# A change to a kernel

A Trainium2 kernel in raw Bass. Each change is traced through the code before it is run; then its result is given, and at the end why.

## The inputs

From the reference program:

~~~python
D_MODEL = 1024
BATCH = 1
SEQ = 512
DEPTH = 2
CHUNK = 64
N_MIXERS = 4
GROUP_WIDTH = D_MODEL // N_MIXERS
MIX_WIDTH = N_MIXERS * GROUP_WIDTH
GM_HEADS = 4
GM_HEAD_DIM = GROUP_WIDTH // GM_HEADS
GM_BLOCK = 128
MLA_HEADS = 4
MLA_NOPE_DIM = 64
MLA_ROPE_DIM = 32
MLA_QK_DIM = MLA_NOPE_DIM + MLA_ROPE_DIM
MLA_V_DIM = GROUP_WIDTH // MLA_HEADS
MLA_Q_RANK = 192
MLA_KV_RANK = 128
ROPE_THETA = 10000.0
ATTN_BLOCK = 128
S5_GROUP = 16
S5_GROUPS = GROUP_WIDTH // S5_GROUP
S5_STATE = 64
S5_DT_MIN = 1e-3
S5_DT_MAX = 1e-1
HG_HEADS = 4
HG_DK = GROUP_WIDTH // HG_HEADS
HG_DV = GROUP_WIDTH // HG_HEADS
D_FF = 2816
CONV_W = 3
DN_ALPHA = (2 * DEPTH) ** 0.25
DN_BETA = (8 * DEPTH) ** -0.25
ADA_SCALE = 0.25
IN_SIZES = (GROUP_WIDTH, GROUP_WIDTH, MLA_Q_RANK, MLA_KV_RANK, MLA_ROPE_DIM,
            GROUP_WIDTH, GROUP_WIDTH, GROUP_WIDTH, GROUP_WIDTH, GROUP_WIDTH)
IN_COLS = sum(IN_SIZES)
IN_SPLITS = tuple(sum(IN_SIZES[:i + 1]) for i in range(len(IN_SIZES) - 1))
~~~

The reference program's inputs, by name, type and shape:

~~~text
x: float32 [1, 512, 1024]
c: float32 [1, 1024]
ln_in_g: float32 [1024]
ln_in_b: float32 [1024]
hg_lb_logits: float32 [2, 256]
w_ada: float32 [2, 1024, 6144]
b_ada: float32 [2, 6144]
w_in: float32 [2, 1024, 2144]
gm_ln_g: float32 [2, 256]
gm_ln_b: float32 [2, 256]
gm_ws: float32 [2, 4, 128, 128]
gm_bs: float32 [2, 4, 128]
mla_q_norm: float32 [2, 192]
mla_kv_norm: float32 [2, 128]
mla_w_uq: float32 [2, 192, 384]
mla_w_ukv: float32 [2, 128, 512]
s5_a_re: float32 [2, 16, 64]
s5_a_im: float32 [2, 16, 64]
s5_b_re: float32 [2, 16, 64, 16]
s5_b_im: float32 [2, 16, 64, 16]
s5_c_re: float32 [2, 16, 16, 64]
s5_c_im: float32 [2, 16, 16, 64]
s5_d: float32 [2, 256]
s5_log_step: float32 [2, 16]
s5_w_glu: float32 [2, 256, 256]
s5_b_glu: float32 [2, 256]
hg_norm_g: float32 [2, 256]
merge_g: float32 [2, 1024]
w_out: float32 [2, 1024, 1024]
ln1_g: float32 [2, 1024]
ln1_b: float32 [2, 1024]
w_up: float32 [2, 1024, 5632]
conv_w: float32 [2, 3, 5632]
conv_b: float32 [2, 5632]
w_down: float32 [2, 2816, 1024]
ln2_g: float32 [2, 1024]
ln2_b: float32 [2, 1024]
~~~

## The kernel

This version passes the check below. Parts that the changes do not touch are left out, as marked.

~~~python
from contextlib import ExitStack
# ... lines 2 to 7 stand in the diff
AX_X = mybir.AxisListType.X
P = 128
D = 1024
T = 512
L = 2
KD = D // P
NB = T // P
CHUNK = 64
NCH = T // CHUNK
# ... lines 17 to 25 left out
ST = 8
# ... lines 27 to 63 stand in the diff
      ("s5_cre", ST * 16), ("s5_cim", ST * 16), ("s5_sre", ST), ("s5_sim", ST), ("s5_sls", ST),
      ("s5_d", CT), ("w_glu", CT * GW), ("b_glu", CT), ("hg_lb", CT * L), ("hg_sel", CT * L), ("hg_g", CT),
# ... lines 66 to 72 stand in the diff
        at[name] = (o, n)
        o += n
    return at, o
# ... lines 76 to 96 stand in the diff
        g2p = sb("g2p", [P, KD])
# ... lines 98 to 104 stand in the diff
            a = taken[0] if at is None else at
            if at is None:
                taken[0] += n
            assert a + n <= SCRATCH, a + n
            return scr[:, a:a + n]
        def tiles(ap, n, w=T):
            return ap.rearrange("p (n w) -> p n w", w=w)
# ... lines 112 to 131 left out
        s50 = taken[0]
# ... lines 133 to 140 left out
        qe = tiles(carve(CT * T, s50 + 3 * CT * T), CT)
        pp = tiles(carve(2 * T, s50 + 8 * T), 2)
# ... lines 143 to 160 stand in the diff
                   "s5_y", "s5_gelu", "s5_glu", "s5_gate", "s5_done"),
            **sems("hg_f", "hg_lnf", "hg_b", "hg_arg", "hg_exp", "hg_ke", "hg_ktr", "hg_ktok", "hg_u", "hg_s", "hg_zero",
                   "hg_larg", "hg_lexp", "hg_lqk", "hg_lmm", "hg_lcp", "hg_omm", "hg_osq", "hg_done"),
            **sems("r_sq", "r_stat", "r_var", "r_sd", "r_diag", "r_bcast", "r_used"),
            **sems("q_mm", "q_out", "k_mm", "k_out", "v_mm", "v_out", "sc_mm", "sc_max", "sc_exp", "sc_norm", "pt_mm", "pt_out",
# ... lines 166 to 171 stand in the diff
            return pa[:, o + a:o + (w if n is None else a + n)]
# ... lines 173 to 175 left out
        def c_f(name, a=0, n=None):
            o, w = CF_AT[name]
            return cf[:, o + a:o + (w if n is None else a + n)]
        ident = c_f("ident")
        ones = c_f("ones")
# ... lines 181 to 187 left out
        def wait_apart(eng, s, value):
            eng.wait_ge(s, value)
            carry[eng]()
        class Chain:
            def __init__(self, eng, s, per_layer):
                self.eng, self.s, self.per, self.l, self.n, self.base = eng, s, per_layer, 0, 0, 0
            def post(self, ins):
                self.n += 1
                ins.then_inc(self.s, 1)
                return ins
            def settle(self):
                self.eng.wait_ge(self.s, self.l * self.per + (self.base + self.n))
# ... lines 200 to 206 left out
            def close(self, ins):
                assert self.per > self.n, self.n
# ... lines 209 to 240 stand in the diff
            sp.wait_ge(S["out_done"], 16)
        @block.tensor
        def _(pe):
            mm = nc.tensor.matmul
            carry[pe] = lambda: mm(banks[7][:, 63:64], ones, ones[:, 0:1], start=True, stop=True)
# ... lines 246 to 252 stand in the diff
                    for k in range(nk):
# ... lines 254 to 285 stand in the diff
                        pe.wait_ge(S["proj_out"], l * NPROJ + U1 + 1)
                    else:
                        pe.wait_ge(S["s5_pin"], l * ST + t)
# ... lines 289 to 301 left out
                for j in range(NPROJ):
# ... lines 303 to 323 left out
                    else:
                        for k in range(KD):
                            last = mm(bank[:, :], w[:, k, :], hm[:, k, :], start=(k == 0), stop=(k == KD - 1))
# ... lines 327 to 337 stand in the diff
                        s5_c(j - 6)
                pe.wait_ge(S["s5_gelu"], l * CT + CT)
                pe.wait_ge(S["proj_out"], l * NPROJ + NPROJ)
# ... lines 341 to 407 left out
                row_stats(qe[:, 0:1, :], 1, P, 76, ones[:, 0:1]).then_inc(S["r_stat"], 1)
                pe.wait_ge(S["r_diag"], l * 7 + 3)
                for r in range(2):
                    last = mm(banks[2 + r][:, :], ones, dg[:, r, :], start=True, stop=True)
                last.then_inc(S["r_bcast"], 1)
                pe.wait_ge(S["r_used"], l * 2 + 1)
                wq = p_a("w_uq").rearrange("p (k h m) -> p k h m", k=2, m=QK)
                ws = p_a("w_uqs").rearrange("p (k h m) -> p k h m", k=2, m=ROPE)
                for h in range(HEADS):
                    if h == 0:
# ... lines 418 to 486 left out
                for g in range(4):
                    last = row_stats(hm[:, 2 * g:2 * g + 2, :], 2, P, 96 + NB * g, ones[:, 0:1])
                last.then_inc(S["r_stat"], 1)
# ... lines 490 to 535 stand in the diff
            carry[v] = lambda: V.memset(idle_col(), 0.0)
            ch = Chain(v, S["dve_chain"], 1024)
            def norm(n):
                v.wait_ge(S["ln_stat"], n)
                mean, sq, var, rstd, mr = (st[:, 4 * i:4 * i + 4] for i in range(5))
                ch.post(V.tensor_scalar(mean, banks[7][:, 64:68], 1.0 / D, None, ALU.mult))
                ch.link(V.tensor_scalar(sq, banks[7][:, 68:72], 1.0 / D, 1e-5, ALU.mult, ALU.add))
                ch.link(V.tensor_tensor(var, mean, mean, ALU.mult))
                ch.link(V.tensor_tensor(var, sq, var, ALU.subtract))
                V.tensor_scalar(var, var, 1e-5, None, ALU.max).then_inc(S["ln_var"], 1)
                v.wait_ge(S["ln_sd"], n)
                ch.link(V.reciprocal(rstd, var))
                ch.link(V.tensor_tensor(mr, mean, rstd, ALU.mult))
                for b in range(NB):
                    ch.post(V.tensor_scalar(dg[:, 0, b * P:(b + 1) * P], ident, rstd[:, b:b + 1], None, ALU.mult))
                for b in range(NB):
                    ins = V.tensor_scalar(dg[:, 1, b * P:(b + 1) * P], ident, mr[:, b:b + 1], None, ALU.mult)
                ins.then_inc(S["ln_diag"], 1)
                v.wait_ge(S["ln_bcast"], n)
                for k in range(KD):
                    ch.post(V.tensor_tensor(xa[:, k, :], xa[:, k, :], banks[0][:, :], ALU.mult))
# ... lines 557 to 562 stand in the diff
                    .then_inc(S["r_var"], 1)
                v.wait_ge(S["r_sd"], n_sd)
                ch.link(V.reciprocal(st[:, dst:dst + width], st[:, dst:dst + width]))
            def diagonals(r, cols, last_inc):
                for b in range(NB):
                    ins = V.tensor_scalar(dg[:, r, b * P:(b + 1) * P], ident, st[:, cols[b]:cols[b] + 1], None, ALU.mult)
                if last_inc:
                    ins.then_inc(S["r_diag"], 1)
# ... lines 571 to 577 stand in the diff
            V.memset(small[:, 91:92], 0.0).then_inc(S["layer_done"], 1)
            with v.Fori(0, L) as l:
                ch.layer(l)
                v.wait_ge(S["ln_x"], (2 * l + 1) * KD)
                v.wait_ge(S["para_in"], 16 * l + 16)
                W = lambda i: sp_[:, i * P:(i + 1) * P]
# ... lines 584 to 628 left out
                        ch.post(V.tensor_scalar(bd[:, r, :, 64 * g:64 * g + 64], src, c_f("pair", g, 1), None, ALU.mult))
                for r, nm in ((0, "s5_cre"), (1, "s5_cim")):
                    src = p_a(nm).rearrange("p (s n) -> p s n", n=16)
# ... lines 632 to 640 left out
                for j in range(L):
                    ins = V.tensor_tensor(small[:, 46 + 2 * j:48 + 2 * j], lg[:, :, j], small[:, 44:46], ALU.subtract)
                ins.then_inc(S["s5_par"], 1)
# ... lines 644 to 646 left out
                ch.link(V.tensor_tensor(small[:, 52:54], small[:, 48:50], small[:, 50:52], ALU.mult))
# ... lines 648 to 655 stand in the diff
                    v.wait_ge(S["s5_b"], l * ST + t + 1)
                    v.wait_ge(S["s5_tab"], l * ST + t + 1)
                    if t:
                        v.wait_ge(S["s5_bp"], l * ST + t)
# ... lines 660 to 677 left out
                def s5_skip(c):
# ... lines 679 to 694 stand in the diff
                                ALU.mult).then_inc(S["ln_par"], 1)
                v.wait_ge(S["proj_out"], l * NPROJ + F1 + 1)
# ... lines 697 to 702 left out
                for c in range(CT):
                    ins = V.tensor_scalar(bc[:, c, :], bc[:, c, :], 2.0 ** -63, None, ALU.max)
# ... lines 705 to 863 left out
                for c in range(CT):
                    for b in range(NB):
                        cols = slice(b * P, (b + 1) * P)
# ... lines 867 to 869 left out
                for c in range(CT):
                    ins = V.tensor_tensor(ym[:, c, :], ym[:, c, :], kc[:, c, :], ALU.mult)
                    ins.then_inc(S["gm_done"], 1)
                rows_rstd(l * 3 + 3, l * 3 + 3, 96, 16, 1.0 / GW, 1e-6, 24)
                for g in range(4):
                    if g >= 2:
                        v.wait_ge(S["r_bcast"], l * 9 + 5 + g - 1)
                    diagonals(g % 2, [24 + 4 * g + b for b in range(NB)], True)
# ... lines 878 to 899 stand in the diff
                        m = i * 4 + r
                        v.wait_ge(S["up_tap"], l * (2 * KF) + i * 4 + r + 1)
                        dst, bank = cv[:, r, :], banks[2 + r]
                        V.scalar_tensor_tensor(dst[:, 1:T], bank[:, 0:T - 1], pb[:, bass.ds(m * 3 + (o + 1), 1)],
                                               dst[:, 1:T], ALU.mult, ALU.add).then_inc(S["up_mid"], 1)
                        v.wait_ge(S["up_mid"], l * (2 * KF) + i * 4 + (r + 1))
                        V.scalar_tensor_tensor(dst[:, 2:T], bank[:, 0:T - 2], pb[:, bass.ds(m * 3 + o, 1)],
                                               dst[:, 2:T], ALU.mult, ALU.add).then_inc(S["up_conv"], 1)
                        if r % 2:
# ... lines 909 to 917 stand in the diff
                ch.close(V.memset(idle_col(), 0.0))
        @block.scalar
        def _(a):
# ... lines 921 to 931 stand in the diff
                for k in range(KD):
                    a.wait_ge(S["ln_normed"], (n - 1) * KD + (k + 1))
# ... lines 934 to 942 stand in the diff
                a.wait_ge(S["para_in"], 16 * l + 16)
                A(W(0), p_a("s5_ls"), ACT.Exp)
                A(small[:, 24:32], p_a("s5_sls"), ACT.Exp).then_inc(S["s5_ang"], 1)
# ... lines 946 to 1046 left out
                a.wait_ge(S["gm_done"], l * CT + CT)
                A(hm[:, 0, :], ym[:, 0, :], ACT.Square)
# ... lines 1049 to 1056 stand in the diff
                        m = i * 4 + r
                        a.wait_ge(S["up_h"], l * KF + i * 2 + (r // 2 + 1))
                        wait_apart(a, S["up_mm"], l * (2 * KF) + i * 4 + r + 1)
                        A(cv[:, r, :], banks[2 + r][:, :], ACT.Identity, scale=pb[:, bass.ds(m * 3 + (o + 2), 1)],
                          bias=pb[:, bass.ds(m + ob, 1)]).then_inc(S["up_tap"], 1)
# ... lines 1062 to 1068 stand in the diff
            G = nc.gpsimd
            carry[g] = lambda: G.tensor_tensor(idle_col(), c_f("half_pi"), c_f("half_pi"), ALU.add)
            g.wait_ge(S["const_in"], 16)
# ... lines 1072 to 1079 left out
            with g.Fori(0, L) as l:
# ... lines 1081 to 1102 left out
                for t in range(ST + 1):
                    if t < ST:
                        add_in(t)
                    if t:
# ... lines 1107 to 1113 stand in the diff
    import concourse.bacc as _bacc
    from concourse.bass_utils import run_bass_kernel_spmd as _run
    a = {k: np.asarray(v) for k, v in inputs.items()}
    def cols(v):
        return np.swapaxes(v.reshape(*v.shape[:-1], -1, P), -1, -2)
    def chunks(w, nk=KD):
        n = w.shape[2] // P
        return w.reshape(L, nk, P, n, P).transpose(0, 3, 2, 1, 4)
# ... lines 1122 to 1125 left out
    krs = np.concatenate([kr[:, :, ROPE // 2:], kr[:, :, :ROPE // 2]], 2)
# ... lines 1127 to 1133 stand in the diff
        return out
# ... lines 1135 to 1167 left out
    pack = lambda names: np.concatenate([par[n].reshape(L, P, w) for n, w in names], 2)
# ... lines 1169 to 1176 left out
    const = {
        "rope_c": rc, "rope_s": rs, "iota": np.tile(t, (P, 1)), "reset": np.tile(t % CHUNK != 0, (P, 1)),
        "ident": np.eye(P), "ones": np.ones((P, P)), "head": head, "nhead": 0.0 - head,
        "pair": np.stack([(p // 16) % 2 == g for g in range(2)], 1), "half_pi": np.full((P, 1), 1.5707963),
        "mask_q": np.tile(p < CHUNK, (P, 1)), "mask_k": np.tile(np.where(p >= CHUNK, NEG, 0.0), (P, 1)),
    }
    s_, t_ = p[:, None], p[None, :]
# ... lines 1184 to 1195 stand in the diff
    for n, v in arrays.items():
# ... lines 1197 to 1200 left out
        args.append(nc.dram_tensor(f"in_{n}", v.shape, mybir.dt.from_np(v.dtype), kind="ExternalInput").ap())
    args.append(nc.dram_tensor("out_0", (P, KD, T), F32, kind="ExternalOutput").ap())
# ... lines 1203 to 1206 left out
~~~

## The check

Each version is built for the chip and then run in the instruction-level simulator with its race detector on. The run must end, and the outputs must be finite and agree with the reference within bounds. A version can fail by a data race, a semaphore race, a deadlock, NaN or inf, wrong values, a read of memory that it has not written, or a refusal by the build. The simulator fills memory that was never written with NaN and refuses most reads of bytes that still belong to an earlier tile. The race detector takes semaphore waits and drains, with what follows from them, as order. Queue order serves between TensorE's matmuls and transposes, except in the row-tile case below; on another engine it does not order a compute instruction's write after an earlier compute instruction's read, whatever the distance. It also counts as data races, when nothing orders them, two engines on one PSUM bank and 32-partition quadrant, reads included; two matmuls from different row tiles of one tiling mode into one bank and quadrant; and two Pool instructions in which different Q7 cores both read or both write the same 16 partitions, the cores being counted from each operand's start partition. A wait on an engine's compute instruction covers its earlier compute instructions. Most reads of SBUF or PSUM bytes last written under another tensor's name are refused, padding included.

## Change 1, to the kernel above

~~~diff
--- before.py
+++ after.py
@@ -2,6 +2,7 @@
 import concourse.bass as bass
 from concourse import mybir
 F32 = mybir.dt.float32
+F32R = mybir.dt.float32r
 I32 = mybir.dt.int32
 ALU = mybir.AluOpType
 ACT = mybir.ActivationFunctionType
@@ -27,37 +28,37 @@
 DFF = 2816
 KF = DFF // P
 NP2 = KF // 2
-DK = KF // 2
 ALPHA = (2 * L) ** 0.25
 SCALE = float(QK) ** -0.5
 LEVELS = [32, 16, 8, 4, 2, 1]
 NEG = -1.0e30
 MAGIC = 12582912.0
 TWO_PI = 6.283185
-MOD_A, MOD_B, MOD_C = 16, 24, 8
 (U0, U1, F0, F1, Q0, Q1, I0, I1, G0, G1, CKV, CQ0, CQ1, AV0, AV1, AU0, AU1) = range(17)
 NPROJ = 17
-def chunk_order():
-    order = [("ada", j) for j in range(MOD_A)]
-    b = MOD_A
-    for j in range(NPROJ):
-        order.append(("win", j))
-        for _ in range(2 if j < MOD_B - NPROJ else 1):
-            order.append(("ada", b))
-            b += 1
-    order += [("out", m) for m in range(KD)]
-    order += [("ada", b + m) for m in range(MOD_C)]
-    order += [("up", m) for m in range(2 * KF)]
-    order += [("down", m) for m in range(2 * KD)]
-    return order
-ORDER = chunk_order()
+ORDER = [("win", j) for j in range(NPROJ)] + [("out", m) for m in range(KD)] + \
+    [("up", m) for m in range(2 * KF)] + [("down", k) for k in range(KF)]
 POS = {c: n for n, c in enumerate(ORDER)}
 RING = 4
+SLOT = KD * P
 NCHUNK = len(ORDER)
 NVIRT = -(-NCHUNK // RING) * RING
 SLOT_TOTAL = [len(range(s, NCHUNK, RING)) for s in range(RING)]
-SCRATCH = 26000
-SLOT = DK * P
+FIRST_OUT, FIRST_UP, FIRST_DOWN = POS[("out", 0)], POS[("up", 0)], POS[("down", 0)]
+NSPLIT = NCHUNK - FIRST_OUT
+SCRATCH = 24064
+MOD_L = 48
+MOD_PRE = MOD_BODY = L * MOD_L // (L + 1)
+MOD_EARLY = 8
+ARING = 2
+assert MOD_PRE * (L + 1) == L * MOD_L and MOD_PRE % ARING == 0
+DOWN_DONE = [KD - 1] + list(range(KD - 1))
+def mods_after(j):
+    if j < MOD_EARLY // 2:
+        return range(2 * j, 2 * j + 2)
+    if 6 <= j < 6 + ST:
+        return range(MOD_EARLY + 3 * (j - 6), MOD_EARLY + 3 * (j - 5))
+    return range(0)
 PA = [("b_ada", 48), ("gm_g", GW), ("gm_b", GW), ("gm_ws", HEADS * P), ("gm_bs", CT * P),
       ("q_norm", 2), ("kv_norm", 1), ("w_uq", 2 * HEADS * QK), ("w_uqs", 2 * HEADS * ROPE), ("w_ukv", 2 * GW),
       ("s5_are", CT * 64), ("s5_aim", CT * 64), ("s5_ls", CT * 64), ("s5_bre", CT * 64), ("s5_bim", CT * 64),
@@ -66,7 +67,7 @@
       ("merge", KD), ("ln1_g", KD), ("ln1_b", KD)]
 PB = [("conv_w", 3 * 2 * KF), ("conv_b", 2 * KF), ("ln2_g", KD), ("ln2_b", KD), ("ln2_a", 1)]
 CF = [("rope_c", T), ("rope_s", T), ("iota", T), ("reset", T), ("ident", P), ("ones", P), ("head", 2), ("nhead", 2),
-      ("pair", 2), ("half_pi", 1), ("mask_q", P), ("mask_k", P), ("levels", 7 * P), ("c", KD), ("lng", KD), ("lnb", KD)]
+      ("pair", 2), ("half_pi", 1), ("mask_q", P), ("mask_k", P), ("levels", 7 * P), ("lng", KD), ("lnb", KD)]
 def offsets(pack):
     at, o = {}, 0
     for name, n in pack:
@@ -76,21 +77,27 @@
 PA_AT, PA_N = offsets(PA)
 PB_AT, PB_N = offsets(PB)
 CF_AT, CF_N = offsets(CF)
-def trunk(nc, x, consts, par_a, par_b, w_ada, w_in, w_out, w_up, w_down, out):
+def trunk(nc, x, consts, c_row, par_a, par_b, w_ada, w_in, w_out, w_up, w_down, out):
     ctx = ExitStack()
     with ctx:
         def sb(name, shape, dt=F32):
             return ctx.enter_context(nc.sbuf_tensor(name, shape, dt))
         banks = [ctx.enter_context(nc.psum_tensor(f"bank{i}", [P, T], F32)) for i in range(8)]
+        def twins(name, shape):
+            with nc.sbuf_tensor(name, shape, F32) as plain:
+                pass
+            return plain, sb(name + "_r", shape, F32R)
         xa = sb("xa", [P, KD, T])
-        hm = sb("hm", [P, KD, T])
-        ym = sb("ym", [P, KD, T])
-        ring = sb("ring", [P, RING, SLOT])
+        hm, hm_r = twins("hm", [P, KD, T])
+        ym, ym_r = twins("ym", [P, KD, T])
+        ring, ring_r = twins("ring", [P, RING, SLOT])
+        ada = sb("ada", [P, ARING, D])
+        silu_c = sb("silu_c", [P, D])
+        mods = sb("mods", [P, L * MOD_L])
         pa = sb("pa", [P, PA_N])
         pb = sb("pb", [P, PB_N])
         cf = sb("cf", [P, CF_N])
-        silu_c = sb("silu_c", [P, KD])
-        mod = sb("mod", [P, 48])
+        mod = sb("mod", [P, 40])
         s1c = sb("s1c", [P, KD])
         s2c = sb("s2c", [P, KD])
         g1p = sb("g1p", [P, KD])
@@ -98,7 +105,7 @@
         ga = sb("ga", [P, 2, KD])
         st = sb("st", [P, 64])
         small = sb("small", [P, 96])
-        scr = sb("scr", [P, SCRATCH])
+        scr, scr_r = twins("scr", [P, SCRATCH])
         idle = sb("idle", [P, 128])
         taken = [0]
         def carve(n, at=None):
@@ -143,18 +150,25 @@
         qk2 = tiles(carve(2 * T, s50 + 12 * T), 2)
         bd = carve(2 * CT * P).rearrange("p (r c n) -> p r c n", r=2, n=P)
         cbd = carve(2 * ST * 32).rearrange("p (r s n) -> p r s n", r=2, n=32)
-        sp_ = carve(12 * P)
+        sp_ = carve(12 * P, s50 + 6 * T)
         dg = tiles(carve(2 * T), 2)
+        yh = tiles(scr_r[:, 0:KD * T], KD)
+        wh0 = KF * T
+        wh = tiles(scr_r[:, wh0:wh0 + RING * SLOT], RING, SLOT)
         hf = tiles(carve(KF * T, 0), KF)
-        cv = tiles(carve(6 * T, KF * T), 6)
-        assert (KF + 6) * T <= taken[0] - 2 * T
+        cv0 = wh0 + RING * SLOT
+        cv = tiles(carve(6 * T, cv0), 6)
+        hs0 = cv0 + 6 * T
+        hs = tiles(scr_r[:, hs0:hs0 + 4 * T], 4)
+        assert hs0 + 4 * T <= taken[0] - 2 * T and taken[0] == SCRATCH
         def sems(*names):
             return {n: ctx.enter_context(nc.semaphore(n)) for n in names}
+        ada_in = [ctx.enter_context(nc.semaphore(f"ada_in{i}")) for i in range(ARING)]
         landed = [ctx.enter_context(nc.semaphore(f"landed{i}")) for i in range(RING)]
         S = {
-            **sems("const_in", "para_in", "parb_in", "x_in", "chunk_used", "layer_done", "mixers_done", "out_done"),
+            **sems("const_in", "para_in", "parb_in", "x_in", "chunk_used", "c_in", "layer_done", "mixers_done", "out_done"),
             **sems("dve_chain", "act_chain", "pool_chain"),
-            **sems("silu_ready", "mod_a", "mod_b", "mod_c", "mod_ready", "ln_par", "ln_sq", "ln_stat", "ln_var", "ln_sd",
+            **sems("silu_ready", "ada_used", "mod_ready", "ln_par", "ln_sq", "ln_stat", "ln_var", "ln_sd",
                    "ln_diag", "ln_bcast", "ln_normed", "ln_x", "h_ready", "resid_mm", "resid"),
             **sems("proj_mm", "proj_out"),
             **sems("s5_ang", "s5_trig", "s5_par", "s5_turn", "s5_tab", "s5_b", "s5_pin", "s5_bp", "s5_pout", "s5_h", "s5_c",
@@ -166,6 +180,7 @@
                    "pv_mm", "mla_done"),
             **sems("gm_var", "gm_sd", "gm_vn", "gm_mm", "gm_done"),
             **sems("up_mm", "up_tap", "up_mid", "up_conv", "up_silu", "up_h"),
+            **sems("w_hi", "w_lo", "y_out", "y_hi", "y_lo", "h_hi", "h_lo", "f_hi", "f_lo", "down_mm"),
         }
         def p_a(name, a=0, n=None):
             o, w = PA_AT[name]
@@ -209,32 +224,38 @@
                 ins.then_inc(self.s, self.per - self.n)
         @block.sync
         def _(sp):
+            sp.dma_start(silu_c[:, :], c_row).then_inc(S["c_in"], 16)
             sp.dma_start(cf[:, :], consts).then_inc(S["const_in"], 16)
             sp.dma_start(xa[:, :, :], x).then_inc(S["x_in"], 16)
+            for i in range(MOD_PRE):
+                if i >= ARING:
+                    sp.wait_ge(S["ada_used"], i - ARING + 1)
+                sp.dma_start(ada[:, i % ARING, :], w_ada[0, i]).then_inc(ada_in[i % ARING], 16)
             with sp.Fori(0, L) as l:
                 sp.wait_ge(S["mixers_done"], l + 1)
                 sp.dma_start(pa[:, :], par_a[l]).then_inc(S["para_in"], 16)
                 def load(n):
                     kind, j = ORDER[n]
                     sp.wait_ge(S["chunk_used"], l * NVIRT + (n + 1))
-                    src = {"ada": w_ada, "win": w_in, "out": w_out, "up": w_up, "down": w_down}[kind]
-                    w = SLOT if kind == "down" else KD * P
-                    sp.dma_start(ring[:, n % RING, 0:w], src[l, j]).then_inc(landed[n % RING], 16)
-                first_up = POS[("up", 0)]
-                for n in range(first_up):
+                    src = {"win": w_in, "out": w_out, "up": w_up, "down": w_down}[kind]
+                    sp.dma_start(ring[:, n % RING, :], src[l, j]).then_inc(landed[n % RING], 16)
+                for n in range(FIRST_UP):
                     load(n)
-                    if n == MOD_A + 4:
+                    if n == 4:
                         sp.wait_ge(S["layer_done"], l + 1)
                         sp.dma_start(pb[:, :], par_b[l]).then_inc(S["parb_in"], 16)
-                used0 = sp.snap(l * NVIRT + (first_up + 1))
+                    for i in mods_after(n):
+                        sp.wait_ge(S["ada_used"], l * MOD_BODY + (MOD_PRE + i - ARING + 1))
+                        sp.dma_start(ada[:, i % ARING, :], w_ada[l + 1, i]).then_inc(ada_in[i % ARING], 16)
+                used0 = sp.snap(l * NVIRT + (FIRST_UP + 1))
                 with sp.Fori(0, NP2) as i:
                     used = sp.snap(used0 + i * 4)
                     need = [used] + [sp.snap(used + r) for r in range(1, 4)]
                     for r in range(4):
-                        n = first_up + r
+                        n = FIRST_UP + r
                         sp.wait_ge(S["chunk_used"], need[r])
-                        sp.dma_start(ring[:, n % RING, 0:KD * P], w_up[l, i * 4 + r]).then_inc(landed[n % RING], 16)
-                for n in range(POS[("down", 0)], NCHUNK):
+                        sp.dma_start(ring[:, n % RING, :], w_up[l, i * 4 + r]).then_inc(landed[n % RING], 16)
+                for n in range(FIRST_DOWN, NCHUNK):
                     load(n)
             sp.wait_ge(S["ln_x"], (2 * L + 1) * KD)
             sp.dma_start(out, xa[:, :, :]).then_inc(S["out_done"], 16)
@@ -246,7 +267,13 @@
             def chunk(l, n):
                 need = l * (16 * SLOT_TOTAL[n % RING]) + 16 * (n // RING + 1)
                 pe.wait_ge(landed[n % RING], need)
-                return ring[:, n % RING, 0:SLOT].rearrange("p (k m) -> p k m", m=P)
+                return ring[:, n % RING, :].rearrange("p (k m) -> p k m", m=P)
+            def parts(n):
+                return [a[:, n % RING, :].rearrange("p (k m) -> p k m", m=P) for a in (wh, ring_r)]
+            def thrice(dst, w_hi, w_lo, x_hi, x_lo, start, stop):
+                first = mm(dst, w_hi, x_hi, start=start, stop=False)
+                mm(dst, w_lo, x_hi, start=False, stop=False)
+                return first, mm(dst, w_hi, x_lo, start=False, stop=stop)
             def row_stats(src, nk, rows, col, rhs):
                 w = rhs.shape[-1]
                 for b in range(NB):
@@ -254,32 +281,27 @@
                         last = mm(banks[7][:, col + w * b:col + w * (b + 1)], src[0:rows, k, b * P:(b + 1) * P],
                                   rhs, start=(k == 0), stop=(k == nk - 1))
                 return last
-            def norm(n):
-                pe.wait_ge(S["ln_sq"], n * KD)
-                row_stats(xa, KD, P, 64, ones[:, 0:1])
-                row_stats(hm, KD, P, 68, ones[:, 0:1]).then_inc(S["ln_stat"], 1)
+            def norm_stats(before, n, k):
+                pe.wait_ge(S["ln_sq"], before * KD + (n + 1))
+                for src, col in ((xa, 64), (hm, 68)):
+                    for b in range(NB):
+                        last = mm(banks[7][:, col + b:col + b + 1], src[:, k, b * P:(b + 1) * P], ones[:, 0:1],
+                                  start=(n == 0 and col + b == 64), stop=(n == KD - 1), skip_group_check=True)
+                if n == KD - 1:
+                    last.then_inc(S["ln_stat"], 1)
+            def norm_spread(n):
                 pe.wait_ge(S["ln_diag"], n)
                 for r in range(2):
                     last = mm(banks[r][:, :], ones, dg[:, r, :], start=True, stop=True)
                 last.then_inc(S["ln_bcast"], 1)
-            def mod_cols(l, j0, j1, bank=7):
-                for j in range(j0, j1):
-                    w = chunk(l, POS[("ada", j)])
-                    for k in range(KD):
-                        last = mm(banks[bank][:, j:j + 1], w[:, k, :], silu_c[:, k:k + 1],
-                                  start=(k == 0), stop=(k == KD - 1))
-                        if k == 0:
-                            last.then_inc(S["chunk_used"], 1)
-                return last
             pe.wait_ge(S["const_in"], 16)
             mm(banks[7][:, 63:64], ones, ones[:, 0:1], start=True, stop=True).then_inc(S["chunk_used"], RING - 1)
-            norm(1)
-            pe.wait_ge(S["silu_ready"], 1)
+            for k in range(KD):
+                norm_stats(0, k, k)
+            norm_spread(1)
             with pe.Fori(0, L) as l:
-                mod_cols(l, 0, MOD_A).then_inc(S["mod_a"], 1)
                 for k in range(KD):
                     pe.wait_ge(S["h_ready"], (2 * l) * KD + (k + 1))
-                b_next = MOD_A
                 def s5_b(t):
                     if t == 0:
                         pe.wait_ge(S["s5_par"], 1 + l)
@@ -327,11 +349,6 @@
                             if k == 0:
                                 last.then_inc(S["chunk_used"], 1)
                     last.then_inc(S["proj_mm"], 1)
-                    n_b = 2 if j < MOD_B - NPROJ else 1
-                    last = mod_cols(l, b_next, b_next + n_b)
-                    if j == NPROJ - 1:
-                        last.then_inc(S["mod_b"], 1)
-                    b_next += n_b
                     if 3 <= j < 3 + ST:
                         s5_b(j - 3)
                     if 6 <= j < 6 + ST:
@@ -490,46 +507,61 @@
                 for g in range(4):
                     pe.wait_ge(S["r_diag"], l * 7 + 4 + g)
                     mm(banks[g][:, :], ones, dg[:, g % 2, :], start=True, stop=True).then_inc(S["r_bcast"], 1)
-                pe.wait_ge(S["r_used"], l * 2 + 2)
                 for m in range(KD):
-                    w = chunk(l, POS[("out", m)])
+                    w_hi, w_lo = parts(FIRST_OUT + m)
+                    pe.wait_ge(S["w_lo"], l * NSPLIT + (m + 1))
                     if m >= 4:
                         pe.wait_ge(S["resid"], (2 * l) * KD + m - 3)
                     for k in range(KD):
-                        last = mm(banks[m % 4][:, :], w[:, k, :], ym[:, k, :], start=(k == 0), stop=(k == KD - 1))
+                        if m == 0:
+                            pe.wait_ge(S["y_lo"], l * KD + (k + 1))
+                        first, last = thrice(banks[m % 4][:, :], w_hi[:, k, :], w_lo[:, k, :], yh[:, k, :],
+                                             ym_r[:, k, :], k == 0, k == KD - 1)
                         if k == 0:
-                            last.then_inc(S["chunk_used"], 1)
+                            first.then_inc(S["chunk_used"], 1)
                     last.then_inc(S["resid_mm"], 1)
-                mod_cols(l, MOD_A + MOD_B, 48, bank=6).then_inc(S["mod_c"], 1)
-                norm(2 * l + 2)
-                wait_apart(pe, S["h_ready"], (2 * l + 1) * KD + KD)
-                first_up = POS[("up", 0)]
+                    if m >= 2:
+                        norm_stats(2 * l + 1, m - 2, m - 2)
+                for k in range(KD - 2, KD):
+                    norm_stats(2 * l + 1, k, k)
+                norm_spread(2 * l + 2)
+                wait_apart(pe, S["h_lo"], l * KD + KD)
                 with pe.Fori(0, NP2) as i:
                     for r in range(4):
-                        n = first_up + r
-                        pe.wait_ge(landed[n % RING],
-                                   l * (16 * SLOT_TOTAL[n % RING]) + i * 16 + 16 * (n // RING + 1))
-                        w = ring[:, n % RING, 0:KD * P].rearrange("p (k m) -> p k m", m=P)
-                        pe.wait_ge(S["up_conv"], l * (2 * KF) + i * 4 + r + 1)
+                        w_hi, w_lo = parts(FIRST_UP + r)
+                        pe.wait_ge(S["w_lo"], l * NSPLIT + i * 4 + (FIRST_UP - FIRST_OUT + r + 1))
+                        pe.wait_ge(S["up_conv"], l * (2 * KF) + i * 4 + (r + 1))
                         for k in range(KD):
-                            last = mm(banks[2 + r][:, :], w[:, k, :], hm[:, k, :], start=(k == 0), stop=(k == KD - 1))
+                            first, last = thrice(banks[2 + r][:, :], w_hi[:, k, :], w_lo[:, k, :], ym_r[:, k, :],
+                                                 hm_r[:, k, :], k == 0, k == KD - 1)
                             if k == 0:
-                                last.then_inc(S["chunk_used"], 1)
+                                first.then_inc(S["chunk_used"], 1)
                         last.then_inc(S["up_mm"], 1)
-                pe.wait_ge(S["up_h"], l * KF + KF + 2)
-                for m in range(KD):
-                    for half in range(2):
-                        w = chunk(l, POS[("down", 2 * m + half)])
-                        if half == 0 and m >= 2:
-                            pe.wait_ge(S["resid"], (2 * l + 1) * KD + m - 1)
-                        for k in range(DK):
-                            last = mm(banks[m % 2][:, :], w[:, k, :], hf[:, half * DK + k, :],
-                                      start=(half == 0 and k == 0), stop=(half == 1 and k == DK - 1))
-                            if k == 0:
-                                last.then_inc(S["chunk_used"], 1)
-                    last.then_inc(S["resid_mm"], 1)
+                def down(k, slot, half, f_need, w_need):
+                    pe.wait_ge(S["f_lo"], f_need)
+                    pe.wait_ge(S["w_lo"], w_need)
+                    w_hi, w_lo = parts(slot)
+                    for m in (DOWN_DONE if k == KF - 1 else range(KD)):
+                        first, last = thrice(banks[m][:, :], w_hi[:, m, :], w_lo[:, m, :], hs[:, half, :],
+                                             hs[:, 2 + half, :], k == 0, k == KF - 1)
+                        if m == (KD - 1 if k == KF - 1 else 0):
+                            first.then_inc(S["chunk_used"], 1)
+                        if k == KF - 1:
+                            last.then_inc(S["resid_mm"], 1)
+                    if k < KF - 1:
+                        last.then_inc(S["down_mm"], 1)
+                w_down0 = FIRST_DOWN - FIRST_OUT
+                pe.wait_ge(S["up_conv"], l * (2 * KF) + (2 * KF + 4))
+                down(0, FIRST_DOWN, 0, l * KF + 1, l * NSPLIT + (w_down0 + 1))
+                with pe.Fori(0, KF // 4) as i:
+                    for r in range(4):
+                        down(1 + r, FIRST_DOWN + 1 + r, (1 + r) % 2, l * KF + i * 4 + (r + 2),
+                             l * NSPLIT + i * 4 + (w_down0 + r + 2))
+                down(KF - 1, NCHUNK - 1, (KF - 1) % 2, l * KF + KF, l * NSPLIT + NSPLIT)
+                for n, k in enumerate(DOWN_DONE):
+                    norm_stats(2 * l + 2, n, k)
                 mm(banks[7][:, 63:64], ones, ones[:, 0:1], start=True, stop=True).then_inc(S["chunk_used"], NVIRT - NCHUNK)
-                norm(2 * l + 3)
+                norm_spread(2 * l + 3)
         @block.vector
         def _(v):
             V = nc.vector
@@ -557,6 +589,17 @@
                 ch.settle()
                 for k in range(KD):
                     V.tensor_tensor(xa[:, k, :], xa[:, k, :], banks[1][:, :], ALU.subtract).then_inc(S["ln_normed"], 1)
+            def modulation(f, dst):
+                slot = f % ARING
+                v.wait_ge(ada_in[slot], 16 * (f // ARING + 1))
+                V.scalar_tensor_tensor(ada[:, slot, :], ada[:, slot, :], 1.0, silu_c[:, :], ALU.mult, ALU.mult,
+                                       accum_out=dst).then_inc(S["ada_used"], 1)
+            def modulation_body(l, i):
+                slot = i % ARING
+                v.wait_ge(ada_in[slot], l * (16 * MOD_BODY // ARING) + 16 * ((MOD_PRE + i) // ARING + 1))
+                V.scalar_tensor_tensor(ada[:, slot, :], ada[:, slot, :], 1.0, silu_c[:, :], ALU.mult, ALU.mult,
+                                       accum_out=mods[:, bass.ds(l * MOD_BODY + (MOD_PRE + i), 1)])\
+                    .then_inc(S["ada_used"], 1)
             def rows_rstd(n_stat, n_sd, cols, width, inv_n, eps, dst):
                 v.wait_ge(S["r_stat"], n_stat)
                 V.tensor_scalar(st[:, dst:dst + width], banks[7][:, cols:cols + width], inv_n, eps, ALU.mult, ALU.add)\
@@ -571,7 +614,12 @@
             v.wait_ge(S["const_in"], 16)
             V.tensor_scalar(ga[:, :, :], c_f("lng", 0, 2 * KD).rearrange("p (a b) -> p a b", a=2), ALPHA, None, ALU.mult)\
                 .then_inc(S["ln_par"], 1)
+            v.wait_ge(S["silu_ready"], 1)
+            for i in range(2 * KD):
+                modulation(i, mods[:, i:i + 1])
             norm(1)
+            for i in range(2 * KD, MOD_PRE):
+                modulation(i, mods[:, i:i + 1])
             V.memset(small[:, 88:89], 0.0).then_inc(S["up_conv"], 4)
             V.memset(small[:, 89:90], 0.0).then_inc(S["up_h"], 2)
             V.memset(small[:, 90:91], 0.0).then_inc(S["mixers_done"], 1)
@@ -648,8 +696,8 @@
                 sel = p_a("hg_sel").rearrange("p (c j) -> p c j", j=L)
                 ch.link(V.tensor_tensor(lb, small[:, 52:54], sel[:, :, 1], ALU.mult))
                 ch.link(V.tensor_scalar(omlb, lb, -1.0, 1.0, ALU.mult, ALU.add))
-                v.wait_ge(S["mod_a"], l + 1)
-                ch.post(V.tensor_tensor(mod[:, 0:16], banks[7][:, 0:16], p_a("b_ada", 0, 16), ALU.add))
+                v.wait_ge(S["ada_used"], l * MOD_BODY + MOD_PRE)
+                ch.post(V.tensor_tensor(mod[:, 0:16], mods[:, bass.ds(l * MOD_L, 16)], p_a("b_ada", 0, 16), ALU.add))
                 ch.settle()
                 V.tensor_scalar(s1c[:, :], mod[:, 8:16], 1.0, 1.0 / ALPHA, ALU.add, ALU.mult).then_inc(S["mod_ready"], 1)
                 def s5_in(t):
@@ -679,16 +727,22 @@
                     v.wait_ge(S["s5_c"], l * ST + 4 * c + 4)
                     V.scalar_tensor_tensor(ym[:, 4 + c, :], ym[:, 4 + c, :], p_a("s5_d", c, 1), banks[4 + c][:, :],
                                            ALU.mult, ALU.add).then_inc(S["s5_y"], 1)
+                for i in range(MOD_EARLY):
+                    modulation_body(l, i)
                 for t in range(ST + 1):
                     if t < ST:
                         s5_in(t)
+                        for i in range(3):
+                            modulation_body(l, MOD_EARLY + 3 * t + i)
                     if t:
                         s5_out(t - 1)
                 s5_skip(0)
                 s5_skip(1)
-                v.wait_ge(S["mod_b"], l + 1)
-                ch.post(V.tensor_tensor(mod[:, 16:40], banks[7][:, 16:40], p_a("b_ada", 16, 24), ALU.add))
-                ch.settle()
+                v.wait_ge(S["ada_used"], l * MOD_BODY + (MOD_PRE + MOD_BODY))
+                ch.post(V.tensor_tensor(mod[:, 16:40], mods[:, bass.ds(l * MOD_L + 16, 24)], p_a("b_ada", 16, 24), ALU.add))
+                ch.post(V.tensor_tensor(g2p[:, :], mods[:, bass.ds(l * MOD_L + 40, 8)], p_a("b_ada", 40, 8), ALU.add))
+                ch.settle()
+                ch.post(V.tensor_scalar(g2p[:, :], g2p[:, :], 1.0, None, ALU.add))
                 ch.post(V.tensor_scalar(g1p[:, :], mod[:, 16:24], 1.0, None, ALU.add))
                 V.tensor_scalar(s2c[:, :], mod[:, 32:40], 1.0, 1.0 / ALPHA, ALU.add, ALU.mult).then_inc(S["mod_ready"], 1)
                 V.tensor_scalar(ga[:, :, :], p_a("ln1_g", 0, 2 * KD).rearrange("p (a b) -> p a b", a=2), ALPHA, None,
@@ -878,22 +932,32 @@
                 for g in range(4):
                     v.wait_ge(S["r_bcast"], l * 9 + 5 + g + 1)
                     for c in range(2):
-                        ins = V.scalar_tensor_tensor(ym[:, 2 * g + c, :], ym[:, 2 * g + c, :], p_a("merge", 2 * g + c, 1),
-                                                     banks[g][:, :], ALU.mult, ALU.mult)
-                ins.then_inc(S["r_used"], 1)
+                        V.scalar_tensor_tensor(ym[:, 2 * g + c, :], ym[:, 2 * g + c, :], p_a("merge", 2 * g + c, 1),
+                                               banks[g][:, :], ALU.mult, ALU.mult).then_inc(S["y_out"], 1)
+                for k in range(KD):
+                    v.wait_ge(S["y_hi"], l * KD + (k + 1))
+                    V.tensor_tensor(ym_r[:, k, :], ym[:, k, :], yh[:, k, :].bitcast(F32), ALU.subtract)\
+                        .then_inc(S["y_lo"], 1)
                 for m in range(KD):
                     v.wait_ge(S["resid_mm"], (2 * l) * KD + m + 1)
                     V.scalar_tensor_tensor(xa[:, m, :], banks[m % 4][:, :], g1p[:, m:m + 1], xa[:, m, :], ALU.mult, ALU.add)\
                         .then_inc(S["resid"], 1)
-                v.wait_ge(S["mod_c"], l + 1)
-                ch.post(V.tensor_tensor(mod[:, 40:48], banks[6][:, 40:48], p_a("b_ada", 40, 8), ALU.add))
-                ch.settle()
-                V.tensor_scalar(g2p[:, :], mod[:, 40:48], 1.0, None, ALU.add).then_inc(S["mixers_done"], 1)
+                V.memset(small[:, 90:91], 0.0).then_inc(S["mixers_done"], 1)
                 norm(2 * l + 2)
                 v.wait_ge(S["parb_in"], 16 * l + 16)
                 v.wait_ge(S["ln_x"], (2 * l + 2) * KD)
                 V.tensor_scalar(ga[:, :, :], p_b("ln2_g", 0, 2 * KD).rearrange("p (a b) -> p a b", a=2), p_b("ln2_a"),
                                 None, ALU.mult).then_inc(S["ln_par"], 1)
+                for k in range(KD):
+                    v.wait_ge(S["h_ready"], (2 * l + 1) * KD + (k + 1))
+                    V.tensor_copy(ym_r[:, k, :], hm[:, k, :]).then_inc(S["h_hi"], 1)
+                    if k:
+                        v.wait_ge(S["h_hi"], l * KD + k)
+                        V.tensor_tensor(hm_r[:, k - 1, :], hm[:, k - 1, :], ym_r[:, k - 1, :].bitcast(F32), ALU.subtract)\
+                            .then_inc(S["h_lo"], 1)
+                v.wait_ge(S["h_hi"], l * KD + KD)
+                V.tensor_tensor(hm_r[:, KD - 1, :], hm[:, KD - 1, :], ym_r[:, KD - 1, :].bitcast(F32), ALU.subtract)\
+                    .then_inc(S["h_lo"], 1)
                 with v.Fori(0, NP2) as i:
                     o = PB_AT["conv_w"][0]
                     for r in range(4):
@@ -909,9 +973,18 @@
                             v.wait_ge(S["up_silu"], l * KF + i * 2 + (r // 2 + 1))
                             V.tensor_tensor(hf[:, bass.ds(i * 2 + r // 2, 1), :].rearrange("p a t -> p (a t)"),
                                             cv[:, r - 1, :], cv[:, 4 + r // 2, :], ALU.mult).then_inc(S["up_h"], 1)
-                for m in range(KD):
-                    v.wait_ge(S["resid_mm"], (2 * l + 1) * KD + m + 1)
-                    V.scalar_tensor_tensor(xa[:, m, :], banks[m % 2][:, :], g2p[:, m:m + 1], xa[:, m, :], ALU.mult, ALU.add)\
+                def inner_low(half, tile, need):
+                    v.wait_ge(S["f_hi"], need)
+                    V.tensor_tensor(hs[:, 2 + half, :], tile, hs[:, half, :].bitcast(F32), ALU.subtract).then_inc(S["f_lo"], 1)
+                inner_low(0, hf[:, 0, :], l * KF + 1)
+                with v.Fori(0, KF // 4) as i:
+                    for r in range(4):
+                        inner_low((1 + r) % 2, hf[:, bass.ds(i * 4 + (1 + r), 1), :].rearrange("p a t -> p (a t)"),
+                                  l * KF + i * 4 + (r + 2))
+                inner_low((KF - 1) % 2, hf[:, KF - 1, :], l * KF + KF)
+                for n, m in enumerate(DOWN_DONE):
+                    v.wait_ge(S["resid_mm"], (2 * l + 1) * KD + (n + 1))
+                    V.scalar_tensor_tensor(xa[:, m, :], banks[m][:, :], g2p[:, m:m + 1], xa[:, m, :], ALU.mult, ALU.add)\
                         .then_inc(S["resid"], 1)
                 norm(2 * l + 3)
                 V.memset(small[:, 94:95], 0.0).then_inc(S["layer_done"], 1)
@@ -921,11 +994,11 @@
             A = nc.scalar.activation
             carry[a] = lambda: A(idle_col(), c_f("half_pi"), ACT.Identity)
             ch = Chain(a, S["act_chain"], 256)
-            def norm(n, sources):
-                for k in range(KD):
-                    if sources is not None:
-                        a.wait_ge(S["resid"], sources + (k + 1))
-                    A(hm[:, k, :], xa[:, k, :], ACT.Square).then_inc(S["ln_sq"], 1)
+            def norm_square(before, n, k):
+                if before is not None:
+                    a.wait_ge(S["resid"], before + (n + 1))
+                A(hm[:, k, :], xa[:, k, :], ACT.Square).then_inc(S["ln_sq"], 1)
+            def norm(n):
                 a.wait_ge(S["ln_var"], n)
                 A(st[:, 8:12], st[:, 8:12], ACT.Sqrt).then_inc(S["ln_sd"], 1)
                 a.wait_ge(S["ln_par"], n)
@@ -934,9 +1007,16 @@
                     A(xa[:, k, :], xa[:, k, :], ACT.Identity, scale=ga[:, 0, k:k + 1], bias=ga[:, 1, k:k + 1])\
                         .then_inc(S["ln_x"], 1)
             a.wait_ge(S["const_in"], 16)
-            A(silu_c[:, :], c_f("c"), ACT.Silu).then_inc(S["silu_ready"], 1)
+            a.wait_ge(S["c_in"], 16)
+            A(silu_c[:, :], silu_c[:, :], ACT.Silu).then_inc(S["silu_ready"], 1)
             a.wait_ge(S["x_in"], 16)
-            norm(1, None)
+            for k in range(KD):
+                norm_square(None, k, k)
+            norm(1)
+            def weights_high(l, q):
+                n = FIRST_OUT + q
+                a.wait_ge(landed[n % RING], l * (16 * SLOT_TOTAL[n % RING]) + 16 * (n // RING + 1))
+                A(wh[:, n % RING, :], ring[:, n % RING, :], ACT.Identity).then_inc(S["w_hi"], 1)
             with a.Fori(0, L) as l:
                 ch.layer(l)
                 W = lambda i: sp_[:, i * P:(i + 1) * P]
@@ -1049,8 +1129,15 @@
                 A(hm[:, 1, :], ym[:, 1, :], ACT.Square).then_inc(S["r_sq"], 1)
                 a.wait_ge(S["r_var"], l * 3 + 3)
                 A(st[:, 24:40], st[:, 24:40], ACT.Sqrt).then_inc(S["r_sd"], 1)
-                a.wait_ge(S["r_used"], l * 2 + 2)
-                norm(2 * l + 2, (2 * l) * KD)
+                for q in range(RING):
+                    weights_high(l, q)
+                for k in range(KD):
+                    a.wait_ge(S["y_out"], l * KD + (k + 1))
+                    A(yh[:, k, :], ym[:, k, :], ACT.Identity).then_inc(S["y_hi"], 1)
+                for m in range(KD):
+                    weights_high(l, RING + m)
+                    norm_square((2 * l) * KD, m, m)
+                norm(2 * l + 2)
                 o, ob = PB_AT["conv_w"][0], PB_AT["conv_b"][0]
                 with a.Fori(0, NP2) as i:
                     for r in range(4):
@@ -1062,7 +1149,32 @@
                         if r % 2:
                             a.wait_ge(S["up_conv"], l * (2 * KF) + i * 4 + r + 1 + 4)
                             A(cv[:, 4 + r // 2, :], cv[:, r, :], ACT.Silu).then_inc(S["up_silu"], 1)
-                norm(2 * l + 3, (2 * l + 1) * KD)
+                        n = FIRST_UP + RING + r
+                        a.wait_ge(landed[n % RING], l * (16 * SLOT_TOTAL[n % RING]) + i * 16 + 16 * (n // RING + 1))
+                        A(wh[:, n % RING, :], ring[:, n % RING, :], ACT.Identity).then_inc(S["w_hi"], 1)
+                def inner_high(half, tile, need):
+                    if need is not None:
+                        wait_apart(a, S["down_mm"], need)
+                    A(hs[:, half, :], tile, ACT.Identity).then_inc(S["f_hi"], 1)
+                w_down0 = FIRST_DOWN - FIRST_OUT
+                wait_apart(a, S["up_h"], l * KF + (KF + 2))
+                inner_high(0, hf[:, 0, :], None)
+                inner_high(1, hf[:, 1, :], None)
+                with a.Fori(0, KF // 4 - 1) as i:
+                    for r in range(4):
+                        n = FIRST_DOWN + RING + r
+                        inner_high(r % 2, hf[:, bass.ds(i * 4 + (2 + r), 1), :].rearrange("p a t -> p (a t)"),
+                                   l * (KF - 1) + i * 4 + (r + 1))
+                        a.wait_ge(landed[n % RING], l * (16 * SLOT_TOTAL[n % RING]) + i * 16 + 16 * (n // RING + 1))
+                        A(wh[:, n % RING, :], ring[:, n % RING, :], ACT.Identity).then_inc(S["w_hi"], 1)
+                done = KF // 4 * 4 - 4 + 2
+                for k in range(done, KF):
+                    inner_high(k % 2, hf[:, k, :], l * (KF - 1) + (k - 1))
+                    if k + 2 < KF:
+                        weights_high(l, w_down0 + k + 2)
+                for n, k in enumerate(DOWN_DONE):
+                    norm_square((2 * l + 1) * KD, n, k)
+                norm(2 * l + 3)
                 ch.close(A(idle_col(), c_f("half_pi"), ACT.Identity))
         @block.gpsimd
         def _(g):
@@ -1107,7 +1219,19 @@
                         add_out(t - 1)
                 G.memset(att[:, :, :], 0.0)
                 G.memset(sbd[:, :, :], 0.0).then_inc(S["hg_zero"], 1)
+                def weights_low(n, need):
+                    g.wait_ge(S["w_hi"], need)
+                    G.tensor_tensor(ring_r[:, n % RING, :], ring[:, n % RING, :], wh[:, n % RING, :].bitcast(F32), ALU.subtract)\
+                        .then_inc(S["w_lo"], 1)
+                for q in range(KD + RING):
+                    weights_low(FIRST_OUT + q, l * NSPLIT + (q + 1))
                 modulate(l, 1, s2c, mod[:, 24:32])
+                q0 = KD + RING
+                with g.Fori(0, (NSPLIT - q0) // 4) as i:
+                    for r in range(4):
+                        weights_low(FIRST_OUT + q0 + r, l * NSPLIT + i * 4 + (q0 + r + 1))
+                for q in range(q0 + (NSPLIT - q0) // 4 * 4, NSPLIT):
+                    weights_low(FIRST_OUT + q, l * NSPLIT + (q + 1))
                 ch.close(G.memset(idle_col(), 0.0))
 def kernel(**inputs):
     import numpy as np
@@ -1127,7 +1251,6 @@
     win = np.concatenate([cu, df, dq, di, dg, ckv, cq[:, :, :QH], kr, cq[:, :, QH:], krs, av, au], 2)
     up = a["w_up"].reshape(L, D, 2, KF, P).transpose(0, 1, 3, 2, 4).reshape(L, D, 2 * DFF)
     pairs = lambda v: v.reshape(*v.shape[:-1], 2, KF, P).swapaxes(-3, -2).reshape(*v.shape[:-1], 2 * DFF)
-    down = a["w_down"].reshape(L, 2, DK, P, KD, P).transpose(0, 4, 1, 3, 2, 5)
     def pad(v):
         out = np.zeros((L, P, v.shape[2]), np.float32)
         out[:, :v.shape[1]] = v
@@ -1184,12 +1307,13 @@
     const["levels"] = np.stack([(s_ // (2 * w) == t_ // (2 * w)) & (s_ % (2 * w) < w) & (t_ % (2 * w) >= w)
                                 for w in LEVELS] + [s_ == t_], 1)
     const = {k: v.astype(np.float32) for k, v in const.items()}
-    const.update(c=cols(a["c"][0]), lng=cols(a["ln_in_g"]), lnb=cols(a["ln_in_b"]))
+    const.update(lng=cols(a["ln_in_g"]), lnb=cols(a["ln_in_b"]))
     consts = np.concatenate([const[n].reshape(P, w) for n, w in CF], 1)
     arrays = {
         "x": np.swapaxes(a["x"][0].T.reshape(KD, P, T), 0, 1), "consts": consts,
-        "par_a": pack(PA), "par_b": pack(PB), "w_ada": chunks(a["w_ada"]), "w_in": chunks(win),
-        "w_out": chunks(a["w_out"]), "w_up": chunks(up), "w_down": down.reshape(L, 2 * KD, P, DK, P),
+        "c_row": np.broadcast_to(a["c"], (P, D)), "par_a": pack(PA), "par_b": pack(PB),
+        "w_ada": a["w_ada"].swapaxes(1, 2).reshape(L + 1, MOD_BODY, P, D), "w_in": chunks(win),
+        "w_out": chunks(a["w_out"]), "w_up": chunks(up), "w_down": a["w_down"].reshape(L, KF, P, D),
     }
     nc = _bacc.Bacc("TRN2", target_bir_lowering=False, num_devices=1)
     args = []
~~~

### Trace

1. Hunks in order.
 - Constants: F32R; ORDER loses "ada" and splits "down" into KF=22 row chunks; SLOT = 1024; SCRATCH 24064; ARING 2; MOD_PRE = MOD_BODY = 32.
 - Buffers: `twins` makes an F32 name and an F32R name over hm, ym, ring and scr; new `ada`, `silu_c` [P,1024], `mods` [P,96]; mod is 40 wide; `sp_` moves to s50+6T; yh, wh, cv, hs go in scratch.
 - Semaphores: ada_in[2], c_in, ada_used, w_hi/w_lo, y_*, h_*, f_*, down_mm.
 - sync: ada prefetch, new ring order.
 - tensor: `parts`, `thrice`, `norm_stats`, out/up/down in three products, down in banks 0 to 7.
 - vector: `modulation`, y_lo, h_hi, h_lo, f_lo.
 - scalar: weights_high, y_hi, inner_high.
 - Pool: weights_low.
 - host: layouts.

2. Chunk counts. NCHUNK = 17+8+44+22 = 91, NVIRT = 92, FIRST_OUT 17, FIRST_UP 25, FIRST_DOWN 69, NSPLIT 74. SLOT_TOTAL is 23, 23, 23, 22. chunk_used starts at RING-1 = 3; load n needs l*92+n+1, so n=3 needs one chunk consumed. Per layer PE increments 17+8+44+22 = 91, plus NVIRT-NCHUNK = 1: 92. For l=1, n=0 needs 93; after layer 0 the count is 95, so chunk 88 (slot 0) must be consumed: consumed count 90 plus 3 gives 93. Chunk 88 is the 89th, so this holds.

3. What does chunk_used mean now? It is posted by `first`, the k=0 hi×hi matmul, before the chunk's other matmuls finish. Load n needs n+1-3 = n-2 chunks started; slot n%4 held chunk n-4, the (n-3)th. Chunk n-3 having started its first matmul means every earlier matmul on PE, chunk n-4's included, is finished. The TensorE page says matmuls complete in program order. In `down`, the posting matmul is the first in its m order: m=0, or m=7 when k=21, matching DOWN_DONE[0]=7. Closed.

4. Does the ring refill race the ACT and Pool readers? PE waits w_lo for the chunk; w_lo follows w_hi; both readers finished before the matmul that posts. Closed. wh slot reuse: weights_high for q writes wh[n%4] while PE may still read chunk n-4. ACT waits `landed` for n, which follows the load, which follows chunk n-4's use. Pool's read of wh precedes w_lo, also before. Closed. Landed counts across layers: slot 0 expects l*368+16*(n//4+1); right. In the up loop, ACT handles n = 29+r+4i: slot 1, 16*(29//4+1)=128+16i; chunk 29 is slot 1's eighth (1,5,…,29). Right. Eleven trips reach n=72, i.e. down chunks 0..3.

5. weights_high order: RING (q 0..3), KD (4..11), 44 in up (12..55), then the down loop: n = 73+r+4i, KF//4-1 = 4 trips, 16 chunks q 56..71; then done = 18: k=18,19 give q = 52+20, 52+21 = 72, 73. Total 74. Pool: 12 + 15 trips of 4 = 72, then 72, 73. Matches. Pool's `n % RING` in the loop: FIRST_OUT+12+r+4i keeps slot; right.

6. Deadlock in the out phase? ACT q=4+m needs chunk 21+m landed, which needs chunk 18+m started on PE (m+2 in out order). For m=0, chunk 21 load needs 22, meaning 19 consumed: 17 win + out 0 and out 1 started. Out 1 needs w_lo 2: ready from the first four. Out m needs y_lo, produced after y_hi. ACT does the y_hi before q=4. For m=7, chunk 28 needs 26 started: out 0..7 is 25 chunks, up 0 is the 26th. So weights_high(l, 11) needs up 0 started, which is PE work after `norm_spread` and `h_lo`. But ACT reaches norm_square(…,7) only after weights_high(l, RING+7). PE needs ln_sq for k=7 before norm_stats and norm_spread. Is the count right?

7. Recount. Load n waits `chunk_used >= n+1`; initial 3. n=21: 22-3 = 19 chunks. n-2 = 19: chunks 0..18, i.e. out 0, out 1. By step 3, n=28: 29-3 = 26 chunks, 0..25; chunk 25 is up 0. However the slot needs only chunk 24 finished, and the wait asks that chunk 25 has started its first matmul. Up 0 sits after `wait_apart(pe, S["h_lo"], l * KD + KD)`. The layer's only other posts before it are the 17 win chunks and 8 out chunks, giving 3+25 = 28. The wait is for 29.

8. Does anything else reach 29? `norm_stats` and `norm_spread` post only ln_stat and ln_bcast. The removed `mod_cols` used to post eight times between out and up; its removal took those away. The extra NVIRT-NCHUNK post comes after `down`. The left-out win lines would have to post twice for one chunk; the old totals (133 chunks, NVIRT 136, closing post 3) fit one per chunk.

9. The cycle at l=0. ACT in `weights_high(l, RING + 7)` waits landed[28 % 4] ≥ 128; sync waits chunk_used ≥ 29 to issue that load; PE posts the 29th on up 0, after norm_stats k=7, norm_spread(2) and h_lo = 8; norm_stats k=7 waits ln_sq = 16, posted by `norm_square(…, 7)`, which ACT's program puts after that same weights_high. Nobody moves. Pool makes the same knot: `range(KD + RING)` takes chunk 28 through weights_low before `modulate(l, 1, …)`, whose normalized input ACT has not produced either.

10. Remaining places, briefly. SBUF: scr falls by 1936 words and ring by 1536; ada, silu_c and mods add about 3150: no growth. Scratch: hs0 = 11264+4096+3072 = 18432, end 20480 ≤ 22016; `taken[0] == SCRATCH` rests on left-out carves. ada: slot i is overwritten only after ada_used i-1, and the body's ada_in count for l=0, i=0 is 16*(32//2+1) = 272, the 17th load on slot 0. Right.

11. Names: ring_r is written by Pool before PE reads it, and the next DMA writes `ring` before ACT reads it. hm_r and ym_r are written before PE's reads; Square rewrites hm before norm_stats. The subtracts are one Pool or Vector instruction with SBUF operands only, and Pool never names PSUM. Closed.

12. Bank 7 in norm_stats: one start at n=0, column 64, clears the bank's bits; other columns overwrite on first touch and then add, as the Trainium skill's PSUM page states for matmuls without `first_mm`. In down, bank 7 is finished first (DOWN_DONE), but the stats wait resid 1, which follows the Vector read of bank 7. Closed.

13. Weighing: the cycle in step 9 is independent of schedule and is met in layer 0, before any up matmul. No build refusal or earlier race was found in the printed lines. Forecast: the run stops with sync, ACT, Pool and PE waiting on each other around chunk 28.

Verdict before the run: it deadlocks (chance of passing: 6 in 100).

### Result

The version deadlocked.

~~~text
DeadlockException: Deadlock detected!
simulate(): machine quiescent with 59 timeline(s) still parked — deadlock:
  core 0 I-1976: parked on SemWait { wait: SyncWait { sync_type: semaphore, id: 206, ant_name: Some("y_lo"), wait_mode: sem_ge_reg, wait_value: None, wait_reg: Some("PE_tmp_1022") }, receive_overhead_ns: 29 }
  core 0 I-1998: parked on
~~~

## Trying a fix

The message, cut after its second entry, parks PE on `y_lo`, before out 0. Step 6 missed this earlier cycle. `load(20)` asks `chunk_used` for 21; the initial 3 and 17 win posts give 20, so out 0 must start. It needs `y_lo`, hence `y_hi`, which ACT issues only after `weights_high(l, 3)` waits for chunk 20. `for q in range(RING)` set it off. `weights_high(l, RING + 7)` and Pool's `range(KD + RING)` repeat the slip at chunk 28. A repair must run ahead by `RING - 1` in both engines, because `first` already posts before a chunk is finished. Separately, the change dropped the second `r_used` post per layer, while PE still waits `l * 2 + 1`: likely only 2 against 3 in layer 1. A separate Vector post restores the count.

~~~diff
--- before.py
+++ after.py
@@ -935,4 +935,5 @@
                         V.scalar_tensor_tensor(ym[:, 2 * g + c, :], ym[:, 2 * g + c, :], p_a("merge", 2 * g + c, 1),
                                                banks[g][:, :], ALU.mult, ALU.mult).then_inc(S["y_out"], 1)
+                V.memset(small[:, 89:90], 0.0).then_inc(S["r_used"], 1)
                 for k in range(KD):
                     v.wait_ge(S["y_hi"], l * KD + (k + 1))
@@ -1130,5 +1131,5 @@
                 a.wait_ge(S["r_var"], l * 3 + 3)
                 A(st[:, 24:40], st[:, 24:40], ACT.Sqrt).then_inc(S["r_sd"], 1)
-                for q in range(RING):
+                for q in range(RING - 1):
                     weights_high(l, q)
                 for k in range(KD):
@@ -1136,5 +1137,5 @@
                     A(yh[:, k, :], ym[:, k, :], ACT.Identity).then_inc(S["y_hi"], 1)
                 for m in range(KD):
-                    weights_high(l, RING + m)
+                    weights_high(l, RING - 1 + m)
                     norm_square((2 * l) * KD, m, m)
                 norm(2 * l + 2)
@@ -1150,5 +1151,5 @@
                             a.wait_ge(S["up_conv"], l * (2 * KF) + i * 4 + r + 1 + 4)
                             A(cv[:, 4 + r // 2, :], cv[:, r, :], ACT.Silu).then_inc(S["up_silu"], 1)
-                        n = FIRST_UP + RING + r
+                        n = FIRST_UP + RING - 1 + r
                         a.wait_ge(landed[n % RING], l * (16 * SLOT_TOTAL[n % RING]) + i * 16 + 16 * (n // RING + 1))
                         A(wh[:, n % RING, :], ring[:, n % RING, :], ACT.Identity).then_inc(S["w_hi"], 1)
@@ -1161,4 +1162,5 @@
                 inner_high(0, hf[:, 0, :], None)
                 inner_high(1, hf[:, 1, :], None)
+                weights_high(l, w_down0 + RING - 1)
                 with a.Fori(0, KF // 4 - 1) as i:
                     for r in range(4):
@@ -1224,8 +1226,8 @@
                     G.tensor_tensor(ring_r[:, n % RING, :], ring[:, n % RING, :], wh[:, n % RING, :].bitcast(F32), ALU.subtract)\
                         .then_inc(S["w_lo"], 1)
-                for q in range(KD + RING):
+                for q in range(KD + RING - 1):
                     weights_low(FIRST_OUT + q, l * NSPLIT + (q + 1))
                 modulate(l, 1, s2c, mod[:, 24:32])
-                q0 = KD + RING
+                q0 = KD + RING - 1
                 with g.Fori(0, (NSPLIT - q0) // 4) as i:
                     for r in range(4):
~~~

ACT now takes q 0 to 2, 3 to 10, 11 to 54, 55, 56 to 71, then 72 and 73: 74 in all. Pool takes 11, then 60, then 3. Chunk 20 needs out 0, chunk 28 needs up 0 and chunk 72 needs down 0, each startable without it. The restored post fits the old `r_used` count. The risks are a race over scratch or the shared names that the deadlock hid, or left-out uses of column 89. Chance of passing: 66 in 100.

The patched version failed with a data race.

~~~text
PsumBankConflict: PSUM bank conflict (core 0): DVE READ(bank7) and the earlier PE WRITE(bank7) both use PSUM bank 7, partitions 0-31, and nothing orders them: the earlier instruction is PE instruction #2639 and engine DVE is only synchronized with PE instructions through #2638. Two engines may not access one 2048-byte PSUM bank within the same 32-partition quadrant at the same time, reads included and whether or not their bytes overlap (here partitions 0-127 on PE and 0-127 on DVE): the bank is one single-ported RAM per partition and the hardware does not arbitrate. On trn2 the NEFF runs to completion and NRT reports TRAINIUM_NC_ERROR_TYPE_PSUM_COLLISION (NRT_EXEC_COMPLETED_WITH_ERR, code 1004), a colliding read can return corrupted data and a colliding Activation or DVE write is mostly dropped; measured for every pairing of a PE write, an Activation read or write and a DVE read or write in one block, clean across quadrants and across banks. Order the two with a semaphore wait, or put them on different banks. (neuron-cc's scheduler fences such pairs, in a pass concourse does not run;
~~~

### A second try, on top of the first

The deadlock is gone and the run gets further, so the first cause stands; a fault it hid now shows. The message, cut at its end, sets a DVE read of bank 7 against PE #2639, with DVE synchronized only through #2638. The printed lines that likely give this pair end the layer. `norm_stats(2 * l + 2, n, k)` at n=7 posts `ln_stat` on its last matmul, and DVE `norm` then reads `banks[7][:, 64:68]`. PE's next instruction is the closing matmul into `banks[7][:, 63:64]`. The change put the statistics before it; earlier it preceded them. Putting it back in front would meet Vector's read of down output 7. After `norm_spread(2 * l + 3)`, `ln_diag` orders it behind both reads. The other norms have no such matmul.

~~~diff
--- before.py
+++ after.py
@@ -561,6 +561,6 @@
                 for n, k in enumerate(DOWN_DONE):
                     norm_stats(2 * l + 2, n, k)
+                norm_spread(2 * l + 3)
                 mm(banks[7][:, 63:64], ones, ones[:, 0:1], start=True, stop=True).then_inc(S["chunk_used"], NVIRT - NCHUNK)
-                norm_spread(2 * l + 3)
         @block.vector
         def _(v):
~~~

DVE posts `ln_diag` after its `banks[7]` statistics reads, so `norm_spread` orders the closing matmul behind them. The post stays one per layer. Sync may hold load 2 of the next layer a little longer, but neither the norm nor `layer_done` needs that load, so no cycle forms. Layer 1 has likely not run yet, so a scratch race, a shared-name refusal or a left-out count may still show there. Chance of passing: 72 in 100.

The patched version passed the check.

The pass bears out both waits-and-order repairs together, though the patched version was not run on a chip. It cures both faults; it gives up the fourth chunk of scalar and Pool look-ahead, which could not land before the consumer started. The first try's "must run ahead by `RING - 1`" is too strict: any order will do in which no work that PE needs for its next post stands behind a wait for a chunk that this post lets in. No run tested the `r_used` hunk alone: its need rests on a left-out post. That the bank 7 pair was the closing matmul was inferred; the pass agrees.

## Why change 1 failed

The rule comes from the code: only `RING - 1` chunks can be ahead of the one in use, since each post comes from a chunk's `first` matmul. Before the change only PE read the chunks, so no Scalar or Pool work that PE waits for stood behind a wait for a chunk to land. In the patched version chunk 19 needs 20 posts, which are there, and `weights_high(l, RING - 1 + 7)` takes chunk 27, needing 28 = 3 + 25.

The second rule: a wait covers PE only up to the instruction that posts, so a bank 7 write issued after the `ln_stat` post is not ordered with Vector's reads. Before the change that write came before the statistics. It needs a later wait, here `ln_diag`.

A chip would hang on the first fault too: the waits can never be met, and the Trainium skill's "Debugging Trainium Hangs" page names such waits as a cause. On the second, its PSUM page says that the hardware does not arbitrate a collision and raises an error.

The trace in hindsight. The forecast of a deadlock was right, but by a later cycle than the one met first. Step 6 passes the real spot: `w_lo` 2 is reached, but "the first four" takes the fourth for granted, and "ACT does the y_hi before q=4" overlooks that q=3 stands in front. Step 13's "around chunk 28" is false: the run stops at chunk 20. The cycle of steps 7 to 9 is real in the printed code (29 wanted, 28 there), but the run stopped before it, so step 13's "is met in layer 0" is false too. Step 4 reaches n=72 without asking what its load waits for: chunk 72 needs down 0 started, and down 0 needs `inner_high(0, …)`, which stood behind it on ACT, a third cycle. Step 10's "22016" is false: 24064 - 1024 = 23040, so the bound still holds. Step 8 notes that the closing post comes after `down`, yet neither it nor step 12 asks what that matmul's write to bank 7 meets; step 12 closes the bank too early. The `r_used` wait was never examined. Step 8 rests partly on left-out win lines, and step 10's `taken[0]` on left-out carves.

To carry over. When a change makes a helper engine process ring slots ahead of the consumer, count each prefetched chunk's load wait against the posts that exist at that point, and check whether the consumer's next post waits on work queued behind the prefetch. When a change moves a posting matmul, check too that any write issued after it to the bank and quadrants that the woken engine reads waits for those reads.
